# A change to a kernel

A Trainium2 kernel in Tile for eight cores. Each change is traced through the code before it is run; then its result is given, and at the end why.

## The inputs

From the reference program:

~~~python
D_MODEL = 1024
BATCH = 1
SEQ = 512
DEPTH = 1
EPS = 1e-6
CONV_CH = D_MODEL
CONV_K = 31
CONV_PAD = (CONV_K - 1) // 2
ATTN_HEADS = 8
ATTN_DH = 64
ATTN_QK = ATTN_HEADS * 2 * ATTN_DH
ATTN_V = ATTN_HEADS * 2 * ATTN_DH
Q_BLOCK = 128
SGU_WIDTH = D_MODEL
SGU_GROUPS = 8
SGU_GROUP_DIM = SGU_WIDTH // SGU_GROUPS
CHUNK = 128
N_BRANCH = 3
D_FF = 4 * D_MODEL
COL_SIZES = (CONV_CH, CONV_CH, ATTN_QK, ATTN_QK, ATTN_V, SGU_WIDTH, SGU_WIDTH, N_BRANCH * D_MODEL)
SPLITS = tuple(int(s) for s in np.cumsum(COL_SIZES)[:-1])
W_IN_COLS = int(sum(COL_SIZES))
kernel_name = "hybrid_conv_diffattn_sgu_encoder"
_first_inputs = setup_float32
_narrow_inputs = setup_float32
~~~

The reference program's inputs, by name, type and shape, before any split over the cores:

~~~text
x: bfloat16 [1, 512, 1024]
norm_mix_pre: bfloat16 [1, 1024]
norm_mix_post: bfloat16 [1, 1024]
w_in: bfloat16 [1, 1024, 10240]
b_gate: bfloat16 [1, 3072]
conv_w: bfloat16 [1, 31, 1024]
conv_b: bfloat16 [1, 1024]
conv_ln_g: bfloat16 [1, 1024]
conv_ln_b: bfloat16 [1, 1024]
lam_q1: bfloat16 [1, 64]
lam_k1: bfloat16 [1, 64]
lam_q2: bfloat16 [1, 64]
lam_k2: bfloat16 [1, 64]
subln_g: bfloat16 [1, 128]
sgu_ln_g: bfloat16 [1, 1024]
sgu_ln_b: bfloat16 [1, 1024]
sgu_w: bfloat16 [1, 8, 128, 128]
sgu_b: bfloat16 [1, 8, 128]
w_proj_conv: bfloat16 [1, 1024, 1024]
w_proj_attn: bfloat16 [1, 1024, 1024]
w_proj_sgu: bfloat16 [1, 1024, 1024]
w_out: bfloat16 [1, 1024, 1024]
norm_ffn_pre: bfloat16 [1, 1024]
norm_ffn_post: bfloat16 [1, 1024]
w_ffn_up: bfloat16 [1, 1024, 4096]
w_ffn_down: bfloat16 [1, 4096, 1024]
~~~

## The kernel

This version passes the check below.

~~~python
import math
import numpy as np
import ml_dtypes
import concourse.bass as bass
from concourse import mybir
BF = mybir.dt.bfloat16
F32 = mybir.dt.float32
I32 = mybir.dt.int32
ACT = mybir.ActivationFunctionType
ALU = mybir.AluOpType
AX = mybir.AxisListType
P = 128
D = 1024
T = 512
KT = 8
EPS = 1e-6
GROUPS = [list(range(8))]
ALL = ("core_a", "core_b", "hbm")
def input_shard_spec():
    return {
        "x": (None, ALL, None),
        "conv_w": (None, None, ALL),
        "conv_b": (None, ALL),
        "sgu_ln_g": (None, ALL),
        "sgu_ln_b": (None, ALL),
        "sgu_w": (None, ALL, None, None),
        "sgu_b": (None, ALL, None),
        "w_ffn_up": (None, None, ALL),
        "w_ffn_down": (None, ALL, None),
    }
def const_table():
    c = np.zeros((P, 576), np.float32)
    c[:, 0:128] = np.eye(128)
    for p in range(P):
        c[p, 128 + p // 4 * 4:132 + p // 4 * 4] = 1.0
        for q in range(4):
            c[p, 256 + 128 * (p % 16 // 8) + 32 * q + p % 8 * 4 + q] = 1.0
        c[p, 512 + p % 32] = 1.0
    for s in range(4):
        for kk in range(8):
            if 4 * kk + s < 31:
                c[4 * kk + s, 544 + 8 * s + kk] = 1.0
    return c.astype(ml_dtypes.bfloat16)
def kernel(tc, ins, outs):
    nc = tc.nc
    out = outs[0]
    pid_s = nc.sync.partition_id()
    pid_g = nc.gpsimd.partition_id()
    ctab = nc.inline_tensor(const_table(), name="ctab")
    slopes = np.array([8.0 * 2.0 ** -(h + 1) for h in range(8)], np.float32)
    stab = nc.inline_tensor(np.repeat(slopes[:, None], P, 1).copy(), name="stab")
    pool_cm = tc.sbuf_pool(name="sb", bufs=1)
    pool = pool_cm.__enter__()
    work_cm = tc.sbuf_pool(name="wk", bufs=2)
    work = work_cm.__enter__()
    ps_cm = tc.psum_pool(name="ps", bufs=8)
    psum = ps_cm.__enter__()
    ET = mybir.EngineType
    try:
        with tc.manual_schedule(engines={ET.PE, ET.Activation, ET.DVE, ET.SP}):
            body(tc, nc, ins, out, pid_s, pid_g, ctab, stab, pool, work, psum)
    finally:
        ps_cm.__exit__(None, None, None)
        work_cm.__exit__(None, None, None)
        pool_cm.__exit__(None, None, None)
def body(tc, nc, ins, out, pid_s, pid_g, ctab, stab, pool, work, psum):
    V, S, PE, G = nc.vector, nc.scalar, nc.tensor, nc.gpsimd
    def sb(shape, name, dt=BF, tag=None):
        return pool.tile(shape, dt, name=name, tag=tag or name)
    def wk(shape, tag, dt=BF):
        return work.tile(shape, dt, name=tag, tag=tag)
    def ps(shape=(P, 512), dt=F32):
        return psum.tile(list(shape), dt, name="b", tag="b")
    def exchange(dst, src, stream, **kw):
        with tc.collective(replica_groups=GROUPS, shared_outs=[dst], sems=1, stream=stream) as cc:
            inc = cc.remote_dma_broadcast_einops(dst, src, remote_sem=cc.sems[0], **kw)
            cc.wait_inc(cc.sems[0], inc, acquire=[dst])
    xo = sb([64, D], "xo")
    nc.sync.dma_start(out=xo[:], in_=ins["x"][0])
    cst = sb([P, 576], "cst")
    prow0 = sb([8, P], "prow0")
    prowB = sb([32, P], "prowB")
    prowA = sb([36, P], "prowA")
    slope = sb([P, 1], "slope", F32)
    ones = sb([P, 512], "ones")
    warm = sb([P, 1], "warm", F32)
    epsx = sb([P, 1], "epsx", F32)
    V.memset(epsx[:], EPS)
    V.memset(ones[:], 1.0)
    def rows(name):
        return ins[name][0].rearrange("(k p) -> k p", p=P)
    S.activation(out=warm[:], in_=epsx[:], func=ACT.Abs_reciprocal_sqrt)
    S.dma_start(out=cst[:, 0:128], in_=ctab[:, 0:128])
    S.dma_start(out=prow0[:], in_=rows("norm_mix_pre"))
    w_in = ins["w_in"][0].rearrange("(k p) (s c) -> p k s c", p=P, s=10)
    flow = []
    def after(d, other):
        tc.add_manual_dep(d.ins, other.ins.name,
                          mybir.DependencyInfo(mybir.DependencyClass.Sync, mybir.DependencyReason.DATA),
                          reason="short DMA queue")
    hold = []
    def bulk(out, in_, depth=4):
        d = nc.sync.dma_start(out=out, in_=in_)
        if hold:
            after(d, hold.pop())
        elif len(flow) >= depth:
            after(d, flow[-depth])
        flow.append(d)
    def load_win(name, slots, tag=None):
        t = sb([P, KT, len(slots), P], name, tag=tag)
        for j, s0 in enumerate(slots):
            for h in (slice(0, 4), slice(4, 8)):
                bulk(t[:, h, j, :], w_in[:, h, s0, bass.ds(pid_s * P, P)])
        return t
    w_qkv = load_win("w_qkv", (2, 3))
    ident = cst[:, 0:128]
    fold = cst[:, 128:256]
    def rsqrt(y, x, shape, n):
        t = wk(shape, n + "t", I32)
        yi = wk(shape, n + "y", I32)
        cur = yi[:].bitcast(F32)
        a = wk(shape, n + "a", F32)
        ops = [lambda: V.tensor_single_scalar(out=t[:], in_=x.bitcast(I32), scalar=1, op=ALU.logical_shift_right),
               lambda: V.tensor_scalar(out=yi[:], in0=t[:], scalar1=-1.0, scalar2=1597463007.0, op0=ALU.mult, op1=ALU.add)]
        for dst in (cur, y):
            ops += [lambda: V.tensor_tensor(out=a[:], in0=cur, in1=cur, op=ALU.mult),
                    lambda: V.scalar_tensor_tensor(out=a[:], in0=a[:], scalar=-0.5, in1=x, op0=ALU.mult, op1=ALU.mult),
                    lambda dst=dst: V.scalar_tensor_tensor(out=dst, in0=a[:], scalar=1.5, in1=cur, op0=ALU.add, op1=ALU.mult)]
        return ops
    def merge(*chains):
        chains = [list(c) for c in chains]
        while any(chains):
            for c in chains:
                if c:
                    c.pop(0)()
    dummy = ps()
    def spin(n):
        for k in range(n):
            PE.matmul(dummy[:], lhsT=ones[:, 0:128], rhs=ones[:], start=True, stop=True)
    spin(6)
    ssx = sb([64, 2], "ssx", F32)
    rx = sb([64, 1], "rx", F32)
    dgx = sb([64, 64], "dgx")
    pp0 = sb([P, 8], "pp0", F32)
    cuts = (0, 2, 4, 8)
    def pieces(t):
        v = t[:].rearrange("p a b f -> p (a b f)")
        return [v[:, 512 * c0:512 * c1].rearrange("p (r k f) -> p r k f", r=8, f=64) for c0, c1 in zip(cuts, cuts[1:])]
    j1 = wk([P, 512], "sm1")
    V.tensor_tensor_reduce(out=j1[0:64, :], in0=xo[:, 0:512], in1=xo[:, 0:512], scale=1.0, scalar=0.0,
                           op0=ALU.mult, op1=ALU.add, accum_out=ssx[:, 0:1])
    j0 = wk([P, 512], "sm0")
    S.activation(out=j0[0:64, :], in_=xo[:, 512:D], func=ACT.Square, accum_out=ssx[:, 1:2])
    V.tensor_tensor(out=ssx[:, 0:1], in0=ssx[:, 0:1], in1=ssx[:, 1:2], op=ALU.add)
    S.activation(out=rx[:], in_=ssx[:, 0:1], func=ACT.Abs_reciprocal_sqrt, scale=1.0 / D, bias=epsx[0:64, :])
    pp_ps = ps((P, 8), BF)
    PE.transpose(pp_ps[:, :], prow0[:], ident[0:8, 0:8])
    V.tensor_scalar(out=dgx[:], in0=ident[0:64, 0:64], scalar1=rx[:], scalar2=None, op0=ALU.mult)
    V.tensor_copy(out=pp0[:], in_=pp_ps[:])
    h_ps = ps((P, 8, 64))
    for k in range(KT):
        PE.matmul(h_ps[:, k, :], lhsT=xo[:, k * P:(k + 1) * P], rhs=dgx[:], start=True, stop=True)
    spin(5)
    hx = sb([P, 8, 64], "hx")
    hTb = sb([P, 8, 8, 64], "hT", tag="t8a")
    hT = pieces(hTb)
    for i in range(3):
        r = slice(cuts[i], cuts[i + 1])
        hold[:] = [V.tensor_tensor(out=hx[:, r, :], in0=h_ps[:, r, :],
                                   in1=pp0[:, r].unsqueeze(2).to_broadcast([P, cuts[i + 1] - cuts[i], 64]), op=ALU.mult)]
        exchange(hT[i].rearrange("p r k f -> p r (k f)"), hx[:, r, :].rearrange("p k f -> p (k f)"), f"h{i}",
                 repeat="R p f -> S p R f")
    last_hx = hold[0]
    def hk(k):
        i = 0 if k < 2 else 1 if k < 4 else 2
        return hT[i][:, :, k - cuts[i], :]
    def o8(acc):
        return acc[:].rearrange("p (r t) -> p r t", r=8)
    w_zab = load_win("w_zab", (1, 0), tag="t4a")
    w_sv = load_win("w_sv", (6,))
    w_v = load_win("w_v", (4,))
    w_su = load_win("w_su", (5,))
    w_g = sb([P, KT, 3, P], "w_g")
    for h in range(4):
        r = slice(2 * h, 2 * h + 2)
        bulk(w_g[:, r].rearrange("p k j c -> p k (j c)"),
             ins["w_in"][0].rearrange("(k p) n -> p k n", p=P)[:, r, bass.ds(pid_s * 384 + 7168, 384)])
    lamv = sb([P, 4, 64], "lamv")
    after(G.dma_start(out=prowA[0:31, :], in_=ins["conv_w"][0]), last_hx)
    G.dma_start(out=prowA[31:32, :], in_=ins["conv_b"][:, :])
    G.dma_start(out=prowA[32:33, :], in_=ins["subln_g"][:, :])
    for j, n in enumerate(("lam_q1", "lam_k1", "lam_q2", "lam_k2")):
        G.dma_start(out=lamv[:, j, :], in_=ins[n][0].partition_broadcast(P))
    G.dma_start(out=slope[:], in_=stab[bass.ds(pid_g, 1), :].rearrange("a p -> p a"))
    G.dma_start(out=prowA[33:36, :], in_=ins["b_gate"][0, bass.ds(pid_g * 384, 384)].rearrange("(k p) -> k p", p=P))
    dist = sb([P, 896], "dist", F32)
    G.iota(dist[:], pattern=[[-1, 896]], base=384, channel_multiplier=1, allow_small_or_imprecise_dtypes=True)
    G.dma_start(out=cst[:, 128:576], in_=ctab[:, 128:576])
    sgw = sb([P, P], "sgw")
    G.dma_start(out=sgw[:], in_=ins["sgu_w"][0, 0])
    sgg = sb([P, P], "sgg")
    sgb = sb([P, P], "sgb")
    G.dma_start(out=sgg[:], in_=ins["sgu_ln_g"][0].partition_broadcast(P))
    G.dma_start(out=sgb[:], in_=ins["sgu_ln_b"][0].partition_broadcast(P))
    sbrow = sb([1, P], "sbrow")
    G.dma_start(out=sbrow[:], in_=ins["sgu_b"][0])
    G.dma_start(out=prowB[0:8, :], in_=rows("conv_ln_g"))
    G.dma_start(out=prowB[8:16, :], in_=rows("conv_ln_b"))
    G.dma_start(out=prowB[16:24, :], in_=rows("norm_mix_post"))
    G.dma_start(out=prowB[24:32, :], in_=rows("norm_ffn_pre"))
    def load_w(name, src, kt, n, tag=None, depth=4):
        t = sb([P, kt, n], name, tag=tag)
        v = src.rearrange("(k p) c -> p k c", p=P)
        for c in range(0, n, 512):
            for h in range(0, kt, 2):
                bulk(t[:, h:h + 2, c:c + 512], v[:, h:h + 2, c:c + 512], depth)
        return t
    wp_b = load_w("wp_b", ins["w_proj_attn"][0], KT, D)
    wp_c = load_w("wp_c", ins["w_proj_sgu"][0], KT, D)
    wp_a = load_w("wp_a", ins["w_proj_conv"][0], KT, D)
    w_out = load_w("w_out", ins["w_out"][0], KT, D)
    gpo = sb([P, 256], "gpo")
    gsrc = ins["norm_ffn_post"][0]
    nc.sync.dma_start(out=gpo[:], in_=bass.AP(tensor=gsrc.tensor, offset=gsrc.offset, ap=[[0, 32], [256, 4], [1, 256]]))
    w_up = load_w("w_up", ins["w_ffn_up"][0], KT, 512, tag="t8e")
    def tok_mm(acc, i, k, rhs):
        for u in range(2):
            PE.matmul(acc[64 * u:64 * u + 64, i, :], lhsT=hk(k)[:, 2 * i + u, :], rhs=rhs,
                      start=(k == 0), stop=(k == KT - 1), tile_position=(0, 64 * u))
    def zT(w, j):
        acc = ps()
        for k in range(KT):
            PE.matmul(o8(acc), lhsT=w[:, k, j, :], rhs=hk(k), start=(k == 0), stop=(k == KT - 1))
        return acc
    def ztok(w, j):
        acc = ps((P, 4, P))
        for i in range(4):
            for k in range(KT):
                tok_mm(acc, i, k, w[:, k, j, :])
        return acc
    qT = sb([P, T], "qT")
    kTn = sb([P, T], "kTn")
    zq, zk = ps(), ps()
    for i in range(3):
        for acc, j in ((zq, 0), (zk, 1)):
            for k in range(cuts[i], cuts[i + 1]):
                PE.matmul(o8(acc), lhsT=w_qkv[:, k, j, :], rhs=hk(k), start=(k == 0), stop=(k == KT - 1))
    S.activation(out=dist[:], in_=dist[:], func=ACT.Abs, scale=slope[:])
    S.activation(out=warm[:], in_=epsx[:], func=ACT.Exp)
    V.tensor_copy(out=qT[:], in_=zq[:])
    S.activation(out=kTn[:], in_=zk[:], func=ACT.Copy, scale=-1.0)
    pex = [[None, None] for _ in range(4)]
    dg = sb([P, 4, 2, P], "dg")
    zs = sb([P, 4, 2], "zs", F32)
    mx = sb([P, 4, 2], "mx", F32)
    def scores(i):
        c = 384 - i * P
        for j in range(2):
            sps = ps()
            PE.matmul(sps[:], lhsT=qT[64 * j:64 * j + 64, i * P:(i + 1) * P], rhs=kTn[64 * j:64 * j + 64, :],
                      start=True, stop=True)
            sm = wk([P, T], f"sm{j}", F32)
            V.tensor_tensor_reduce(out=sm[:], in0=sps[:], in1=dist[:, c:c + T], scale=0.125, scalar=3.0e38,
                                   op0=ALU.add, op1=ALU.min, accum_out=mx[:, i, j:j + 1])
            stage(2)
            pj = sb([P, T], f"pex{i}{j}", tag=f"e{2*i+j}")
            S.activation(out=pj[:], in_=sm[:], func=ACT.Exp, scale=-1.0, bias=mx[:, i, j:j + 1],
                         accum_out=zs[:, i, j:j + 1])
            pex[i][j] = pj
    pp = sb([P, 36], "pp", F32)
    ppB = sb([P, 32], "ppB", F32)
    dcv = sb([P, 31, 32], "dcv")
    def stage(n):
        for _ in range(n):
            if lam_steps:
                lam_steps.pop(0)()
    zb = ps()
    def zb_part(k0, k1):
        for k in range(k0, k1):
            PE.matmul(o8(zb), lhsT=w_zab[:, k, 0, :], rhs=hk(k), start=(k == 0), stop=(k == KT - 1))
    lam_init = 0.8 - 0.6 * math.exp(-0.3 * 0)
    lprod = sb([P, 2, 64], "lprod", F32)
    lsum = sb([P, 2], "lsum", F32)
    lexp = sb([P, 2], "lexp", F32)
    lw = sb([P, 8], "lw", F32)
    lam, iL, nlam, thr, epsL = (lw[:, j:j + 1] for j in (0, 1, 2, 3, 4))
    V.tensor_tensor(out=lprod[:], in0=lamv[:, 0:4:2, :], in1=lamv[:, 1:4:2, :], op=ALU.mult)
    V.tensor_reduce(out=lsum[:], in_=lprod[:], axis=AX.X, op=ALU.add)
    S.activation(out=lexp[:], in_=lsum[:], func=ACT.Exp)
    lam_steps = [
        lambda: V.tensor_tensor(out=lam, in0=lexp[:, 0:1], in1=lexp[:, 1:2], op=ALU.subtract),
        lambda: V.tensor_scalar(out=lam, in0=lam, scalar1=lam_init, scalar2=None, op0=ALU.add),
        lambda: V.tensor_scalar(out=nlam, in0=lam, scalar1=-1.0, scalar2=None, op0=ALU.mult),
        lambda: V.tensor_tensor(out=iL, in0=lam, in1=nlam, op=ALU.max),
        lambda: V.tensor_scalar(out=iL, in0=iL, scalar1=1.0, scalar2=None, op0=ALU.max),
        lambda: V.reciprocal(out=iL, in_=iL),
        lambda: V.tensor_tensor(out=nlam, in0=nlam, in1=iL, op=ALU.mult),
        lambda: V.tensor_scalar(out=thr, in0=iL, scalar1=1.8446743e19, scalar2=None, op0=ALU.mult),
        lambda: V.tensor_tensor(out=thr, in0=thr, in1=thr, op=ALU.mult),
        lambda: V.tensor_scalar(out=epsL, in0=iL, scalar1=iL, scalar2=EPS, op0=ALU.mult, op1=ALU.mult),
        lambda: V.tensor_scalar(out=epsL, in0=epsL, scalar1=1e-30, scalar2=None, op0=ALU.max),
    ]
    za = ps()
    def za_part(k0, k1):
        for k in range(k0, k1):
            PE.matmul(o8(za), lhsT=w_zab[:, k, 1, :], rhs=hk(k), start=(k == 0), stop=(k == KT - 1))
    zb_part(0, 4)
    ppa_ps = ps((P, 36), BF)
    PE.transpose(ppa_ps[:, :], prowA[:], ident[0:36, 0:36])
    V.tensor_copy(out=pp[:], in_=ppa_ps[:])
    ppw = sb([P, 31], "ppw")
    V.tensor_scalar(out=ppw[:], in0=ppa_ps[:, 0:31], scalar1=0.5, scalar2=None, op0=ALU.mult)
    G.tensor_tensor(out=dcv[:], in0=cst[:, 512:544].unsqueeze(1).to_broadcast([P, 31, 32]),
                    in1=ppw[:].unsqueeze(2).to_broadcast([P, 31, 32]), op=ALU.mult)
    scores(0)
    zb_part(4, 8)
    scores(1)
    tzb = sb([P, T], "tzb", F32)
    S.activation(out=tzb[:], in_=zb[:], func=ACT.Tanh, scale=0.5)
    za_part(0, 4)
    scores(2)
    za_part(4, 8)
    ap_ = sb([P, 544], "apad")
    G.memset(ap_[:, 0:16], 0.0)
    G.memset(ap_[:, 528:544], 0.0)
    scores(3)
    V.scalar_tensor_tensor(out=ap_[:, 16:528], in0=tzb[:], scalar=1.0, in1=za[:], op0=ALU.add, op1=ALU.mult)
    stage(20)
    svz = ztok(w_sv, 0)
    S.activation(out=warm[:], in_=epsx[:], func=ACT.Gelu)
    cgs = [ps() for _ in range(4)]
    for j in range(31):
        for g in range(4):
            c = j % 4
            PE.matmul(cgs[g][32 * c:32 * c + 32, :], lhsT=dcv[32 * g:32 * g + 32, j, :],
                      rhs=ap_[32 * g:32 * g + 32, 1 + j:513 + j], start=(j < 4), stop=(j >= 27),
                      tile_position=(32 * g, 32 * c))
    csb = sb([P, 4, T], "csb", tag="csb")
    def vz_part(i0, i1):
        for i in range(i0, i1):
            for k in range(KT):
                tok_mm(vz, i, k, w_v[:, k, 0, :])
    vv = sb([P, 4, P], "vv")
    nb = sb([P, 8], "nb", F32)
    sso = sb([P, 4], "sso", F32)
    rz = sb([P, 4, 2], "rz", F32)
    def diag(i):
        t = slice(i, i + 2)
        V.reciprocal(out=rz[:, t, :], in_=zs[:, t, :])
        V.tensor_tensor(out=rz[:, t, :], in0=rz[:, t, :], in1=lw[:, 1:3].unsqueeze(1).to_broadcast([P, 2, 2]), op=ALU.mult)
        for ii in (i, i + 1):
            for j in range(2):
                V.tensor_scalar(out=dg[:, ii, j, :], in0=ident, scalar1=rz[:, ii, j:j + 1], scalar2=None, op0=ALU.mult)
    def attend_t(i):
        at = ps((P, 4, P))
        for k in range(4):
            for j in range(2):
                PE.matmul(at[:, k, :], lhsT=pex[i][j][:, k * P:(k + 1) * P], rhs=dg[:, i, j, :],
                          start=(j == 0), stop=(j == 1))
        ats = sb([P, 4, P], f"ats{i % 3}")
        V.tensor_copy(out=ats[:], in_=at[:])
        return ats
    def attend_o(i, ats):
        o_ps = o_box[0]
        for k in range(4):
            PE.matmul(o_ps[:, i, :], lhsT=ats[:, k, :], rhs=vv[:, k, :], start=(k == 0), stop=(k == 3))
    def osq(i):
        j2 = wk([P, P], "junko")
        S.activation(out=j2[:], in_=o_box[0][:, i, :], func=ACT.Square, accum_out=sso[:, i:i + 1])
    gsv = sb([P, 4, P], "gsv")
    sgst = sb([P, 4, 2], "sgst", F32)
    def sv_gelu(i):
        S.activation(out=gsv[:, i, :], in_=svz[:, i, :], func=ACT.Gelu, accum_out=sgst[:, i, 0:1])
    def sv_sq(i):
        j3 = wk([P, P], "junks")
        V.tensor_tensor_reduce(out=j3[:], in0=gsv[:, i, :], in1=gsv[:, i, :], scale=1.0, scalar=0.0,
                               op0=ALU.mult, op1=ALU.add, accum_out=sgst[:, i, 1:2])
    bgh = sb([P, 3], "bgh", F32)
    V.tensor_scalar(out=bgh[:], in0=pp[:, 33:36], scalar1=0.5, scalar2=None, op0=ALU.mult)
    gT = sb([P, 3, T], "gT")
    tgs = {}
    def gate(g):
        gz = zT(w_g, g)
        tgs[g] = wk([P, T], "tg")
        S.activation(out=tgs[g][:], in_=gz[:], func=ACT.Tanh, scale=0.5, bias=bgh[:, g:g + 1])
    def gate_out(g):
        V.tensor_scalar(out=gT[:, g, :], in0=tgs[g][:], scalar1=0.5, scalar2=0.5, op0=ALU.mult, op1=ALU.add)
    def gate_mm(gz, g, k0, k1):
        for k in range(k0, k1):
            PE.matmul(o8(gz), lhsT=w_g[:, k, g, :], rhs=hk(k), start=(k == 0), stop=(k == KT - 1))
    def gate_act(gz, g):
        tgs[g] = wk([P, T], "tg")
        S.activation(out=tgs[g][:], in_=gz[:], func=ACT.Tanh, scale=0.5, bias=bgh[:, g:g + 1])
    o_box = []
    diag(0)
    def su_mm(k0, k1):
        for k in range(k0, k1):
            PE.matmul(o8(suz), lhsT=w_su[:, k, 0, :], rhs=hk(k), start=(k == 0), stop=(k == KT - 1))
    for i in range(4):
        sv_gelu(i)
    diag(2)
    a0 = attend_t(0)
    a1 = attend_t(1)
    vz = ps((P, 4, P))
    vz_part(0, 4)
    V.tensor_copy(out=csb[:, 0, :], in_=cgs[0][:])
    for g in (1, 2, 3):
        S.activation(out=csb[:, g, :], in_=cgs[g][:], func=ACT.Copy)
    S.activation(out=vv[:], in_=vz[:], func=ACT.Copy)
    for i in range(4):
        j3 = wk([P, P], "junks")
        S.activation(out=j3[:], in_=gsv[:, i, :], func=ACT.Square, accum_out=sgst[:, i, 1:2])
    sgall = sb([P, 8, 8], "sgall", F32)
    exchange(sgall[:], sgst[:].rearrange("p a b -> p (a b)"), "sg", repeat="R p f -> S p R f")
    a2 = attend_t(2)
    suz = ps()
    su_mm(0, 3)
    o_ps = ps((P, 4, P))
    o_box.append(o_ps)
    attend_o(0, a0)
    attend_o(1, a1)
    a3 = attend_t(3)
    cps = ps()
    for g in range(4):
        PE.matmul(cps[32 * g:32 * g + 32, :], lhsT=cst[:, 512:544], rhs=csb[:, g, :], start=True, stop=True,
                  tile_position=(0, 32 * g))
    cT = sb([P, T], "cT")
    S.activation(out=cT[:], in_=cps[:], func=ACT.Identity, bias=pp[:, 31:32])
    cA = sb([P, 8, 64], "cA")
    exchange(cA[:], cT[:].rearrange("p (s f) -> p s f", s=8), "cA", rearrange="R p S f -> S p R f")
    attend_o(2, a2)
    su_mm(3, 6)
    attend_o(3, a3)
    for i in range(4):
        osq(i)
    su_mm(6, 8)
    gu = sb([P, T], "gu")
    S.activation(out=gu[:], in_=suz[:], func=ACT.Gelu)
    S.activation(out=warm[:], in_=epsx[:], func=ACT.Abs_reciprocal_sqrt)
    gz0 = ps()
    gate_mm(gz0, 0, 0, 5)
    csq = sb([P, 8, 64], "csq")
    cst_ps = ps((P, 2, 64))
    cmu = sb([P, 64], "cmu", F32)
    cmub = sb([P, 64], "cmub")
    lngh = sb([P, 16], "lngh", F32)
    cmu2 = sb([P, 64], "cmu2", F32)
    cvar = sb([P, 64], "cvar", F32)
    cx = sb([P, 8, 64], "cx")
    crs = sb([P, 64], "crs")
    def csum(u, src):
        for k in range(KT):
            PE.matmul(cst_ps[:, u, :], lhsT=ones[:, 0:128], rhs=src[:, k, :], start=(k == 0), stop=(k == KT - 1))
    rn = sb([P, 8], "rn", F32)
    ro = sb([P, 4], "ro", F32)
    sst = sb([P, 8], "sst", F32)
    ssv = sst[:].rearrange("p (a b) -> p a b", b=2)
    mu = sb([P, 4], "mu", F32)
    mu2 = sb([P, 4], "mu2", F32)
    merge(
        [lambda: V.tensor_reduce(out=sst[:], in_=sgall[:].rearrange("p r f -> p f r"), axis=AX.X, op=ALU.add),
         lambda: V.tensor_scalar(out=mu[:], in0=ssv[:, :, 0], scalar1=1.0 / D, scalar2=None, op0=ALU.mult),
         lambda: V.tensor_tensor(out=mu2[:], in0=mu[:], in1=mu[:], op=ALU.mult),
         lambda: V.scalar_tensor_tensor(out=nb[:, 4:8], in0=ssv[:, :, 1], scalar=1.0 / D, in1=mu2[:],
                                        op0=ALU.mult, op1=ALU.subtract),
         lambda: V.tensor_scalar(out=nb[:, 4:8], in0=nb[:, 4:8], scalar1=0.0, scalar2=EPS, op0=ALU.max, op1=ALU.add)],
        [lambda: V.tensor_scalar(out=nb[:, 0:4], in0=sso[:], scalar1=1.0 / P, scalar2=epsL, op0=ALU.mult, op1=ALU.add),
         lambda: V.tensor_scalar(out=sso[:], in0=sso[:], scalar1=thr, scalar2=None, op0=ALU.is_lt)])
    S.activation(out=rn[:], in_=nb[:], func=ACT.Abs_reciprocal_sqrt)
    V.tensor_tensor(out=csq[:], in0=cA[:], in1=cA[:], op=ALU.mult)
    gate_mm(gz0, 0, 5, 8)
    csum(0, cA)
    csum(1, csq)
    V.tensor_tensor(out=ro[:], in0=rn[:, 0:4], in1=sso[:], op=ALU.mult)
    on = sb([P, 4, P], "on")
    for i in range(4):
        S.activation(out=on[:, i, :], in_=o_ps[:, i, :], func=ACT.Copy, scale=ro[:, i:i + 1])
    ppb_ps = ps((P, 32), BF)
    PE.transpose(ppb_ps[:, :], prowB[:], ident[0:32, 0:32])
    wt_ps = ps((P, P), BF)
    PE.transpose(wt_ps[:], sgw[:], ident)
    wsT = sb([P, P], "wsT")
    gvn = sb([P, 4, P], "gvn")
    def gvn_step(i):
        V.tensor_scalar(out=gvn[:, i, :], in0=gsv[:, i, :], scalar1=mu[:, i:i + 1], scalar2=rn[:, 4 + i:5 + i],
                        op0=ALU.subtract, op1=ALU.mult)
    merge(
        [lambda i=i: gvn_step(i) for i in range(4)]
        + [lambda: V.tensor_tensor(out=gvn[:], in0=gvn[:], in1=sgg[:].unsqueeze(1).to_broadcast([P, 4, P]), op=ALU.mult),
           lambda: V.tensor_tensor(out=gvn[:], in0=gvn[:], in1=sgb[:].unsqueeze(1).to_broadcast([P, 4, P]), op=ALU.add)],
        [lambda: V.tensor_scalar(out=cmu[:], in0=cst_ps[:, 0, :], scalar1=1.0 / D, scalar2=None, op0=ALU.mult),
         lambda: V.tensor_tensor(out=cmu2[:], in0=cmu[:], in1=cmu[:], op=ALU.mult),
         lambda: V.scalar_tensor_tensor(out=cvar[:], in0=cst_ps[:, 1, :], scalar=1.0 / D, in1=cmu2[:],
                                        op0=ALU.mult, op1=ALU.subtract),
         lambda: V.tensor_scalar(out=cvar[:], in0=cvar[:], scalar1=0.0, scalar2=EPS, op0=ALU.max, op1=ALU.add),
         lambda: V.tensor_copy(out=cmub[:], in_=cmu[:])])
    S.activation(out=wsT[:], in_=wt_ps[:], func=ACT.Copy)
    S.activation(out=ppB[:], in_=ppb_ps[:], func=ACT.Copy)
    S.activation(out=crs[:], in_=cvar[:], func=ACT.Abs_reciprocal_sqrt)
    S.activation(out=warm[:], in_=epsx[:], func=ACT.Tanh)
    gate_act(gz0, 0)
    def bk(t, n=8):
        return t[:].unsqueeze(1).to_broadcast([P, n, 64])
    def bf(ap, n=8):
        return ap.unsqueeze(2).to_broadcast([P, n, 64])
    gz1 = ps()
    gate_mm(gz1, 1, 0, 8)
    ot_ps = ps((P, T), BF)
    for i in range(4):
        PE.transpose(ot_ps[:, i * P:(i + 1) * P], on[:, i, :], ident)
    oT = sb([P, T], "oT")
    oA = sb([P, 8, 64], "oA")
    V.tensor_scalar(out=oT[:], in0=ot_ps[:], scalar1=pp[:, 32:33], scalar2=1.0 - lam_init, op0=ALU.mult, op1=ALU.mult)
    exchange(oA[:], oT[:].rearrange("p (s f) -> p s f", s=8), "oA", rearrange="R p S f -> S p R f")
    gz2 = ps()
    gate_mm(gz2, 2, 0, 2)
    gate_act(gz1, 1)
    mps = ps((P, 4, P))
    for i in range(4):
        PE.matmul(mps[:, i, :], lhsT=ones[0:1, 0:128], rhs=sbrow[:], start=True, stop=False)
        PE.matmul(mps[:, i, :], lhsT=gvn[:, i, :], rhs=wsT[:], start=False, stop=True)
    gate_mm(gz2, 2, 2, 8)
    gate_out(0)
    for h in range(2):
        r = slice(4 * h, 4 * h + 4)
        V.tensor_tensor(out=cx[:, r, :], in0=cA[:, r, :], in1=bk(cmub, 4), op=ALU.subtract)
    gate_out(1)
    sT = sb([P, T], "sT")
    V.tensor_tensor(out=sT[:], in0=mps[:].rearrange("p a b -> p (a b)"), in1=gu[:], op=ALU.mult)
    sA = sb([P, 8, 64], "sA")
    exchange(sA[:], sT[:].rearrange("p (s f) -> p s f", s=8), "sA", rearrange="R p S f -> S p R f")
    V.tensor_scalar(out=lngh[:], in0=ppB[:, 0:16], scalar1=0.5, scalar2=None, op0=ALU.mult)
    for h in range(2):
        r = slice(4 * h, 4 * h + 4)
        V.tensor_tensor(out=cx[:, r, :], in0=cx[:, r, :], in1=bk(crs, 4), op=ALU.mult)
    gate_act(gz2, 2)
    gate_out(2)
    gA = sb([P, 8, 3, 64], "gA")
    gAn = gA[:].rearrange("p r g f -> p (r g) f")
    exchange(gA[:], gT[:].rearrange("p g (s f) -> p g s f", s=8), "gA", rearrange="R p g S f -> S p R g f")
    cth = sb([P, 8, 64], "cth")
    aA = sb([P, 8, 64], "aA")
    for h in range(2):
        r = slice(4 * h, 4 * h + 4)
        for k in range(4 * h, 4 * h + 4):
            if k % 3 == 2:
                S.activation(out=cx[:, k, :], in_=cx[:, k, :], func=ACT.Identity, scale=lngh[:, k:k + 1],
                             bias=lngh[:, 8 + k:9 + k])
            else:
                V.tensor_scalar(out=cx[:, k, :], in0=cx[:, k, :], scalar1=lngh[:, k:k + 1], scalar2=lngh[:, 8 + k:9 + k],
                                op0=ALU.mult, op1=ALU.add)
        S.activation(out=cth[:, r, :], in_=cx[:, r, :], func=ACT.Tanh)
    for h in range(2):
        r = slice(4 * h, 4 * h + 4)
        V.scalar_tensor_tensor(out=aA[:, r, :], in0=cth[:, r, :], scalar=1.0, in1=cx[:, r, :], op0=ALU.add, op1=ALU.mult)
    S.activation(out=warm[:], in_=epsx[:], func=ACT.Abs_reciprocal_sqrt)
    def proj(w, act):
        acc = ps((P, 8, 64))
        for m in range(8):
            for k in range(KT):
                PE.matmul(acc[:, m, :], lhsT=w[:, k, m * P:(m + 1) * P], rhs=act[:, k, :],
                          start=(k == 0), stop=(k == KT - 1))
        return acc
    yb = proj(wp_b, oA)
    tb = sb([P, 8, 64], "tb", tag="e4")
    V.tensor_tensor(out=tb[:], in0=yb[:], in1=gAn[:, 8:16, :], op=ALU.mult)
    yc = proj(wp_c, sA)
    tcc = sb([P, 8, 64], "tcc", tag="e5")
    V.tensor_tensor(out=tcc[:], in0=yc[:], in1=gAn[:, 16:24, :], op=ALU.mult)
    V.tensor_tensor(out=tb[:], in0=tb[:], in1=tcc[:], op=ALU.add)
    xoT = sb([P, 8, 64], "xoT", tag="e7")
    xo_ps = ps((P, 8, 64), BF)
    for k in range(KT):
        PE.transpose(xo_ps[:, k, :], xo[:, k * P:(k + 1) * P], ident[0:64, 0:64])
    S.activation(out=xoT[:], in_=xo_ps[:], func=ACT.Copy)
    ta = sb([P, 8, 64], "ta", tag="e3")
    mixin = sb([P, 8, 64], "mixin", tag="e2")
    for h in range(2):
        acc = ps((P, 4, 64))
        for m in range(4):
            for k in range(KT):
                PE.matmul(acc[:, m, :], lhsT=wp_a[:, k, (4 * h + m) * P:(4 * h + m + 1) * P], rhs=aA[:, k, :],
                          start=(k == 0), stop=(k == KT - 1))
        r = slice(4 * h, 4 * h + 4)
        V.tensor_tensor(out=ta[:, r, :], in0=acc[:], in1=gAn[:, r, :], op=ALU.mult)
        V.tensor_tensor(out=mixin[:, r, :], in0=tb[:, r, :], in1=ta[:, r, :], op=ALU.add)
    xog = sb([P, 8, 64], "xog", tag="pex_x")
    V.tensor_tensor(out=xog[:], in0=xo_ps[:], in1=bf(ppB[:, 24:32]), op=ALU.mult)
    foldf = sb([P, P], "foldf", F32)
    V.tensor_copy(out=foldf[:], in_=fold)
    st = sb([P, 3], "st", F32)
    V.memset(st[:], 0.0)
    gpp = sb([P, 8], "gpp", F32)
    V.tensor_tensor(out=gpp[:], in0=ppB[:, 16:24], in1=ppB[:, 24:32], op=ALU.mult)
    msq = sb([P, 8, 64], "msq", tag="e0")
    gm = sb([P, 8, 64], "gm", tag="e1")
    gmg = sb([P, 8, 64], "gmg")
    accs = [ps((P, 4, 64)), ps((P, 4, 64))]
    def wo(m0, m1, k0, k1):
        for mm in range(m0, m1):
            for k in range(k0, k1):
                PE.matmul(accs[mm // 4][:, mm % 4, :], lhsT=w_out[:, k, mm * P:(mm + 1) * P], rhs=mixin[:, k, :],
                          start=(k == 0 and mm % 4 == 0), stop=(k == KT - 1 and mm % 4 == 3))
    wo(0, 8, 0, 4)
    for h in range(2):
        wo(4 * h, 4 * h + 4, 4, 8)
        r = slice(4 * h, 4 * h + 4)
        S.activation(out=msq[:, r, :], in_=accs[h][:], func=ACT.Square)
        V.tensor_tensor(out=gmg[:, r, :], in0=accs[h][:], in1=bf(gpp[:, 4 * h:4 * h + 4], 4), op=ALU.mult)
    r_ps = ps((P, 64))
    for k in range(KT):
        PE.matmul(r_ps[:], lhsT=ones[:, 0:128], rhs=msq[:, k, :], start=(k == 0), stop=(k == KT - 1))
    dummy = ps()
    for k in range(11):
        PE.matmul(dummy[:], lhsT=ones[:, 0:128], rhs=ones[:], start=True, stop=True)
    rm = sb([P, 64], "rm", F32)
    S.activation(out=rm[:], in_=r_ps[:], func=ACT.Abs_reciprocal_sqrt, scale=1.0 / D, bias=epsx[:])
    x1 = sb([P, 2, 64, 4], "x1", tag="e6")
    x1g = sb([P, 8, 64], "x1g")
    hAb = sb([P, 8, 8, 64], "hA", tag="t8c")
    hA = pieces(hAb)
    for h in range(3):
        r = slice(cuts[h], cuts[h + 1])
        V.tensor_tensor(out=x1g[:, r, :], in0=gmg[:, r, :], in1=bk(rm, cuts[h + 1] - cuts[h]), op=ALU.mult)
        hold[:] = [V.tensor_tensor(out=x1g[:, r, :], in0=x1g[:, r, :], in1=xog[:, r, :], op=ALU.add)]
        exchange(hA[h].rearrange("p r k f -> p r (k f)"), x1g[:, r, :].rearrange("p k f -> p (k f)"), f"x{h}",
                 repeat="R p f -> S p R f")
    w_dn = load_w("w_dn", ins["w_ffn_down"][0], 4, D, tag="t8b")
    for h in range(2):
        r = slice(4 * h, 4 * h + 4)
        V.tensor_tensor(out=gm[:, r, :], in0=accs[h][:], in1=bf(ppB[:, 16 + 4 * h:20 + 4 * h], 4), op=ALU.mult)
    V.tensor_tensor(out=gm[:], in0=gm[:], in1=bk(rm), op=ALU.mult)
    V.tensor_tensor(out=x1[:].rearrange("p kk t q -> p q kk t"), in0=gm[:].rearrange("p (q kk) t -> p q kk t", kk=2),
                    in1=xoT[:].rearrange("p (q kk) t -> p q kk t", kk=2), op=ALU.add)
    fT = sb([P, 4, 4, 8, 16], "fT", tag="t4a")
    ups = [ps() for _ in range(4)]
    def up(f, h):
        for k in range(cuts[h], cuts[h + 1]):
            PE.matmul(ups[f][:].rearrange("p (r t) -> p r t", r=8), lhsT=w_up[:, k, f * P:(f + 1) * P],
                      rhs=hA[h][:, :, k - cuts[h], :], start=(k == 0), stop=(k == KT - 1))
    for h in range(2):
        for f in range(4):
            up(f, h)
    for f in range(4):
        up(f, 2)
        rl = wk([P, T], "rl")
        S.activation(out=rl[:], in_=ups[f][:], func=ACT.Relu)
        rv = rl[:].rearrange("p (s t i) -> p s t i", s=8, t=4)
        V.tensor_tensor(out=fT[:, f].rearrange("p t s i -> p s t i"), in0=rv, in1=rv, op=ALU.mult)
    np_ = (P, 64, 64)
    toks = (slice(0, 2), slice(2, 3), slice(3, 4))
    x1t = sb([P, 3, 256], "x1t", F32, tag="dist")
    x1_ps = ps((P, 3, 256), BF)
    for u in range(3):
        for kk in range(2):
            PE.transpose(x1_ps[0:np_[u], u, kk * P:(kk + 1) * P],
                         x1[:, kk, 16 * toks[u].start:16 * toks[u].stop, :].rearrange("p j q -> p (j q)"), ident)
    V.tensor_copy(out=x1t[:, 0, :], in_=x1_ps[:, 0, :])
    V.tensor_copy(out=x1t[0:64, 1:3, :], in_=x1_ps[0:64, 1:3, :])
    for u in range(3):
        j4 = wk([P, 256], "junk4")
        S.activation(out=j4[0:np_[u], :], in_=x1t[0:np_[u], u, :], func=ACT.Square, accum_out=st[0:np_[u], u:u + 1])
    partb = sb([P, 4, D], "part", tag="t8a")
    fAb = sb([P, 4, D], "fA", tag="t8e")
    rA0 = sb([P, 8, 256], "rA0", tag="t8d")
    rAb = sb([64, 2, 8, 256], "rAb", tag="t8c")
    rA = (rA0[:], rAb[:, 0], rAb[:, 1])
    veps = sb([P, 3], "veps", F32)
    accd = {}
    def mms(t, dh, f0, f1):
        if f0 == 0:
            accd[t, dh] = ps()
        for f in range(f0, f1):
            lhs = fT[:, f, t].rearrange("p s i -> p (s i)")
            PE.matmul(accd[t, dh][:], lhsT=lhs, rhs=w_dn[:, f, dh * 512:dh * 512 + 512], start=(f == 0), stop=(f == 3))
    def evac(t, dh):
        dst, src = partb[:, t, dh * 512:dh * 512 + 512], accd[t, dh]
        if t == 3 and dh == 1:
            S.activation(out=dst[:, 0:256], in_=src[:, 0:256], func=ACT.Copy)
            V.tensor_copy(out=dst[:, 256:512], in_=src[:, 256:512])
        elif dh == 0:
            S.activation(out=dst, in_=src[:], func=ACT.Copy)
        else:
            V.tensor_copy(out=dst, in_=src[:])
    def send(u):
        exchange(fAb[:, toks[u], :], partb[:, toks[u], :], f"f{u}", rearrange="R (S i) t f -> S (R i) t f")
    ovA = out[0].rearrange("(r a j) (q f) -> a (j q) r f", r=8, a=2, q=4)
    ovB = out[0].rearrange("(r a j) (q f) -> a (j q) r f", r=8, a=4, q=4)
    ov = (ovA[0], ovB[2], ovB[3])
    def final(u):
        n = np_[u]
        f_ps = ps((P, 256))
        for q in range(4):
            for c in range(n // 32):
                PE.matmul(f_ps[32 * c:32 * c + 32, :], lhsT=cst[:, 256 + 128 * (c % 2) + 32 * q:288 + 128 * (c % 2) + 32 * q],
                          rhs=fAb[:, toks[u].start + c // 2, q * 256:q * 256 + 256], start=(q == 0), stop=(q == 3),
                          tile_position=(0, 32 * c))
        fs = wk([P, 1], "fs", F32)
        j5 = wk([P, 256], "junk5")
        S.activation(out=j5[0:n, :], in_=f_ps[0:n, :], func=ACT.Square, accum_out=fs[0:n, :])
        tmp = wk([P, 256], "tmpf", F32)
        V.tensor_tensor(out=tmp[0:n, :], in0=f_ps[0:n, :], in1=gpo[0:n, :], op=ALU.mult)
        m_ps = ps((P, 1))
        PE.matmul(m_ps[0:n, :], lhsT=foldf[0:n, 0:n], rhs=fs[0:n, :], start=True, stop=True)
        fac = wk([P, 1], "fac", F32)
        S.activation(out=fac[0:n, :], in_=m_ps[0:n, :], func=ACT.Abs_reciprocal_sqrt, scale=1.0 / D, bias=veps[0:n, u:u + 1])
        res = sb([P, 256], f"res{u}")
        V.scalar_tensor_tensor(out=res[0:n, :], in0=tmp[0:n, :], scalar=fac[0:n, :], in1=x1t[0:n, u, :],
                               op0=ALU.mult, op1=ALU.add)
        exchange(rA[u], res[0:n, :], f"r{u}", repeat="R p f -> S p R f")
        nc.sync.dma_start(out=ov[u], in_=rA[u])
    for n in range(4):
        mms(n // 2, n % 2, 0, 3)
    for n in range(4):
        mms(n // 2, n % 2, 3, 4)
        evac(n // 2, n % 2)
    send(0)
    v_ps = ps((P, 3))
    PE.matmul(v_ps[:], lhsT=foldf[:], rhs=st[:], start=True, stop=True)
    V.tensor_scalar(out=veps[:], in0=v_ps[:], scalar1=1.0 / D, scalar2=EPS, op0=ALU.mult, op1=ALU.add)
    V.tensor_tensor(out=veps[:], in0=veps[:], in1=veps[:], op=ALU.mult)
    V.tensor_scalar(out=veps[:], in0=veps[:], scalar1=EPS, scalar2=None, op0=ALU.mult)
    for t in (2, 3):
        for dh in range(2):
            mms(t, dh, 0, 4)
            evac(t, dh)
        send(t - 1)
    for u in range(3):
        final(u)
~~~

## The check

Each version is built for the chip and then run in the instruction-level simulator with its race detector on. The run must end, and the outputs must be finite and agree with the reference within bounds. A version can fail by a data race, a semaphore race, a deadlock, NaN or inf, wrong values, a read of memory that it has not written, or a refusal by the build. The simulator fills memory that was never written with NaN and refuses most reads of bytes that still belong to an earlier tile. Tile gives a tile its slot at its first write; tiles of one tag take their slots in the order in which the code first writes them, while other ready work may be reordered; a deadlock over slots is found when the kernel is built.

## Change 1, to the kernel above

~~~diff
--- before.py
+++ after.py
@@ -113,6 +113,8 @@
                 bulk(t[:, h, j, :], w_in[:, h, s0, bass.ds(pid_s * P, P)])
         return t
     w_qkv = load_win("w_qkv", (2, 3))
+    dist = sb([P, 896], "dist", F32)
+    G.iota(dist[:], pattern=[[-1, 896]], base=384, channel_multiplier=1, allow_small_or_imprecise_dtypes=True)
     ident = cst[:, 0:128]
     fold = cst[:, 128:256]
     def rsqrt(y, x, shape, n):
@@ -185,29 +187,29 @@
         r = slice(2 * h, 2 * h + 2)
         bulk(w_g[:, r].rearrange("p k j c -> p k (j c)"),
              ins["w_in"][0].rearrange("(k p) n -> p k n", p=P)[:, r, bass.ds(pid_s * 384 + 7168, 384)])
+    def gload(out, in_):
+        after(G.dma_start(out=out, in_=in_), last_hx)
     lamv = sb([P, 4, 64], "lamv")
-    after(G.dma_start(out=prowA[0:31, :], in_=ins["conv_w"][0]), last_hx)
-    G.dma_start(out=prowA[31:32, :], in_=ins["conv_b"][:, :])
-    G.dma_start(out=prowA[32:33, :], in_=ins["subln_g"][:, :])
+    gload(out=prowA[0:31, :], in_=ins["conv_w"][0])
+    gload(out=prowA[31:32, :], in_=ins["conv_b"][:, :])
+    gload(out=prowA[32:33, :], in_=ins["subln_g"][:, :])
     for j, n in enumerate(("lam_q1", "lam_k1", "lam_q2", "lam_k2")):
-        G.dma_start(out=lamv[:, j, :], in_=ins[n][0].partition_broadcast(P))
-    G.dma_start(out=slope[:], in_=stab[bass.ds(pid_g, 1), :].rearrange("a p -> p a"))
-    G.dma_start(out=prowA[33:36, :], in_=ins["b_gate"][0, bass.ds(pid_g * 384, 384)].rearrange("(k p) -> k p", p=P))
-    dist = sb([P, 896], "dist", F32)
-    G.iota(dist[:], pattern=[[-1, 896]], base=384, channel_multiplier=1, allow_small_or_imprecise_dtypes=True)
-    G.dma_start(out=cst[:, 128:576], in_=ctab[:, 128:576])
+        gload(out=lamv[:, j, :], in_=ins[n][0].partition_broadcast(P))
+    gload(out=slope[:], in_=stab[bass.ds(pid_g, 1), :].rearrange("a p -> p a"))
+    gload(out=prowA[33:36, :], in_=ins["b_gate"][0, bass.ds(pid_g * 384, 384)].rearrange("(k p) -> k p", p=P))
+    gload(out=cst[:, 128:576], in_=ctab[:, 128:576])
     sgw = sb([P, P], "sgw")
-    G.dma_start(out=sgw[:], in_=ins["sgu_w"][0, 0])
+    gload(out=sgw[:], in_=ins["sgu_w"][0, 0])
     sgg = sb([P, P], "sgg")
     sgb = sb([P, P], "sgb")
-    G.dma_start(out=sgg[:], in_=ins["sgu_ln_g"][0].partition_broadcast(P))
-    G.dma_start(out=sgb[:], in_=ins["sgu_ln_b"][0].partition_broadcast(P))
+    gload(out=sgg[:], in_=ins["sgu_ln_g"][0].partition_broadcast(P))
+    gload(out=sgb[:], in_=ins["sgu_ln_b"][0].partition_broadcast(P))
     sbrow = sb([1, P], "sbrow")
-    G.dma_start(out=sbrow[:], in_=ins["sgu_b"][0])
-    G.dma_start(out=prowB[0:8, :], in_=rows("conv_ln_g"))
-    G.dma_start(out=prowB[8:16, :], in_=rows("conv_ln_b"))
-    G.dma_start(out=prowB[16:24, :], in_=rows("norm_mix_post"))
-    G.dma_start(out=prowB[24:32, :], in_=rows("norm_ffn_pre"))
+    gload(out=sbrow[:], in_=ins["sgu_b"][0])
+    gload(out=prowB[0:8, :], in_=rows("conv_ln_g"))
+    gload(out=prowB[8:16, :], in_=rows("conv_ln_b"))
+    gload(out=prowB[16:24, :], in_=rows("norm_mix_post"))
+    gload(out=prowB[24:32, :], in_=rows("norm_ffn_pre"))
     def load_w(name, src, kt, n, tag=None, depth=4):
         t = sb([P, kt, n], name, tag=tag)
         v = src.rearrange("(k p) c -> p k c", p=P)
~~~

### Trace

**Step 1. The hunks.**
- Hunk 1 puts `dist = sb([P, 896], "dist", F32)` and `G.iota(dist[:], ...)` right after `w_qkv`. It touches pool tag `dist` (896 × 4 = 3584 bytes per partition) and the GpSimd stream.
- Hunk 2a adds `gload(out, in_)`, which issues `G.dma_start` and calls `after(..., last_hx)`.
- Hunk 2b routes the `prowA`, `lamv`, `slope`, `cst[:, 128:576]`, `sgw`, `sgg`, `sgb`, `sbrow` and `prowB` loads through `gload`. Previously only the first `prowA` load had that edge.
- Hunk 2c removes the old `dist` tile and iota. Shapes, sources and destinations of the loads are the same on both sides.

**Step 2. Names.** `after` is defined before `bulk`, earlier in the code than `gload`. `last_hx = hold[0]` is set directly after the three-trip exchange loop, also earlier. At trip i=0 `hold[:]` is the list with the op on `hx[:, 0:2, :]`, at i=1 the one on `2:4`, at i=2 the one on `4:8`. No `bulk` call runs between trips, so `hold` is not popped inside the loop and `hold[0]` is the trip-2 instruction. The first `bulk` of `w_zab` pops the list, but `last_hx` keeps its own reference. The parameter `out` of `gload` hides the kernel's `out` only inside that function. All calls pass `out=` and `in_=` by keyword. Names resolve.

**Step 3. Is `dist` written before it is read, and by whom?** The writer is the iota: pattern `[[-1, 896]]`, base 384, channel multiplier 1, so element (p, c) is 384 + p − c. It is the same text as before. The first reader is `S.activation(out=dist[:], in_=dist[:], func=ACT.Abs, scale=slope[:])`, long after the new place. Between the new place and the old one no line names `dist`, so no access changes its order against another access to that tile. Scores then read `dist[:, c:c + T]` with c = 384, 256, 128, 0; the largest end is 896, in bounds. Tile tracks the read after write from iota to the activation across engines. The values are the same.

**Step 4. Does the earlier first write disturb a slot?** Tag `dist` in pool `sb` has bufs=1. Its other user is `x1t = sb([P, 3, 256], "x1t", F32, tag="dist")`, 3072 bytes, first written after the FFN up stage by `V.tensor_copy(out=x1t[:, 0, :], ...)`. The order of first writes is still `dist`, then `x1t`. The last reader of `dist` is the `tensor_tensor_reduce` of `scores(3)`, earlier on the same Vector stream than that copy. The slot's release depends on instructions that precede the copy, so no slot cycle arises. The pool footprint is the same set of tags at the same sizes.

**Step 5. Is the iota legal, and what are its neighbours on GpSimd?** It writes SBUF fp32 from the GpSimd engine; the Trainium skill's GPSIMD page lists `iota` as work for that engine and says each core works on its own 16 partitions. It reads no tensor, so the page's hazard of one core reading what another core wrote has no reader here. Its later neighbours in code order are whatever the exchanges place there and the `gload` DMAs. None reads or writes `dist`. The next Pool compute, `G.tensor_tensor(out=dcv[:], ...)`, reads `cst[:, 512:544]` and `ppw`, not `dist`.

**Step 6. Can the added edges form a cycle?** This is the main suspicion: every load now waits for `last_hx`, so does `last_hx` need any of them? The chain back from `last_hx` is:
- `h_ps`, from matmuls on `xo` and `dgx`;
- `dgx`, from `ident[0:64, 0:64]` and `rx`;
- `rx`, from `ssx` and `epsx`;
- `pp0`, from the transpose of `prow0` with `ident[0:8, 0:8]`.

`xo` comes from `nc.sync.dma_start`. `cst[:, 0:128]` and `prow0` come from `S.dma_start`, outside `gload`. `ident` is `cst[:, 0:128]`; the gload writes `cst[:, 128:576]`, disjoint columns. Even if dependency tracking were coarse over the tile, the edge would run from the earlier reads of `ident` to the later load, the same direction as the new edge. No gload destination appears in the chain.

**Step 7. Queue order against the edges.** Vector is a manually scheduled engine. In code order it runs the three `hx` products, and only later the readers of loads: `lprod` from `lamv`, `pp` from the transpose of `prowA`, and the scores. So Vector reaches `last_hx` without waiting on a gload. PE before it holds the spins, the `pp_ps` transpose and eight `h_ps` matmuls, none needing a gload. ScalarE before it needs `epsx`, `xo` and `ssx`, and issues its own DMAs.

GpSimd is not in the `engines=` set, so a gload might be placed ahead of exchange work. Suppose a gload sits before the send of trip 0: it stalls the stream until `last_hx`. Does `last_hx` wait on that send? The send reads `hx[:, 0:2, :]`; `last_hx` writes `hx[:, 4:8, :]` and reads `h_ps` and `pp0`. The three slices 0:2, 2:4 and 4:8 do not overlap. Whole-tile tracking would run into the question in the earlier version too, since the first `prowA` load already carried that edge after the same exchanges. That last remark alone closes nothing; the disjoint slices do.

**Step 8. Across cores.** Each core's sends of `h0` to `h2` depend on its own `hx`, which needs no receipt from a peer. A gload delayed to `last_hx` delays only the local core. The receive wait sits on `hT`, read by `hk(k)` matmuls, after `last_hx` in data order. No cross-core loop closes.

**Step 9. Every delayed reader.**
- `slope` is read by the Abs activation, so the activation waits for that load.
- `prowA` is filled by pieces 0:31, 31:32, 32:33 and 33:36: 36 rows, all before `PE.transpose(ppa_ps[:, :], prowA[:], ident[0:36, 0:36])`.
- `lamv` has four pieces j = 0..3, all before `lprod`.
- `prowB` rows 0:8, 8:16, 16:24, 24:32 total 32, before the `ppb_ps` transpose.
- `cst[:, 128:576]` precedes `dcv`, the `cps` matmuls, `foldf` and `final`.
- `sgw`, `sgg`, `sgb` and `sbrow` precede the SGU part.

Each is a tile read after a tile write, for which Tile generates the semaphores.

**Step 10. Semaphores.** The added edges are `DependencyClass.Sync` from a Vector instruction to Pool-issued DMAs. The Trainium skill's DMA page says any wait happens on the issuing sequencer before dispatch, so such a wait is an ordinary one on GpSimd. The edge only adds ordering; no increment or wait is removed. `after` already serves the same producer and consumer engines. How the builder merges repeated waits is not printed.

**Step 11. Weighing.** Nothing found reads early, reorders a writer or closes a loop. The riskiest new arrangement is that every GpSimd load is held on `last_hx`; it closes on `S.dma_start(out=cst[:, 0:128], in_=ctab[:, 0:128])` and `S.dma_start(out=prow0[:], in_=rows("norm_mix_pre"))`, which feed `last_hx` outside the held loads. For the moved iota, the Abs activation after it is the first reader. The forecast is a pass, with a small residue for scheduling of the GpSimd stream that the printed lines do not show.

Verdict before the run: it passes the check (chance of passing: 94 in 100).

### Result

The version passed the check.

## Why change 1 passed

A near version read memory that it had not written, or went out of bounds:

~~~text
concourse.bass_interp.WorkerFailure: Worker process crashed during simulation: 1 (exit code 1), 2 (exit code 1), 3 (exit code 1), 4 (exit code 1), 5 (exit code 1), 6 (exit code 1), 7 (exit code 1), 8 (exit code 1)
Worker 1 raised RuntimeError: Attempt to read data for sbuf tensor cst_111 (id: 7) accessed memory that's uninitialized
(The other workers' errors are in this exception's `raised`, and on stderr.)
~~~

From that version to this one:

~~~diff
--- before.py
+++ after.py
@@ -198,4 +198,5 @@
     gload(out=slope[:], in_=stab[bass.ds(pid_g, 1), :].rearrange("a p -> p a"))
     gload(out=prowA[33:36, :], in_=ins["b_gate"][0, bass.ds(pid_g * 384, 384)].rearrange("(k p) -> k p", p=P))
+    gload(out=cst[:, 128:576], in_=ctab[:, 128:576])
     sgw = sb([P, P], "sgw")
     gload(out=sgw[:], in_=ins["sgu_w"][0, 0])
~~~

The change rewrites a run of `G.dma_start` calls as `gload` and moves the iota, so it could most easily break by losing one load. The line that holds is `gload(out=cst[:, 128:576], in_=ctab[:, 128:576])`: the other write to `cst`, `S.dma_start(out=cst[:, 0:128], in_=ctab[:, 0:128])`, stops at column 128.

The near version lacks exactly that line, and its message reports a read of uninitialized memory in `cst_111`. Columns 128 to 575 then have no writer, while `dcv` and the `cps` matmuls read `cst[:, 512:544]`, `foldf` copies `fold = cst[:, 128:256]`, and `final` reads columns from 256. The message names the tensor but no reader; `G.tensor_tensor(out=dcv[:], ...)` is first in code order and so likely. The rule, that each column read needs an earlier write, comes from the check and the message.

The added waits close no loop, by the code: `last_hx` needs `h_ps`, `dgx` and `pp0`, which come from `xo`, `prow0` and `cst[:, 0:128]`, none of them loaded through `gload`. The iota keeps its text, and no line between its two places names `dist`.

On a chip. No chip run of this version is shown, and a pass in the simulator leaves that open.

The trace in hindsight. The forecast was right. Step 9 decided the load count, listing `cst[:, 128:576]` before `dcv`, the `cps` matmuls, `foldf` and `final`; step 6 decided the added waits.

Step 8 is false in "read by `hk(k)` matmuls, after `last_hx` in data order". `last_hx` makes only `hx[:, 4:8, :]`; for k = 0 to 3 `hk(k)` reads pieces fed by `hx[:, 0:2, :]` and `hx[:, 2:4, :]`, so only k = 4 to 7 follow it by data. Its "delays only the local core" is too strong as well: the held load of `cst[:, 128:576]` feeds `dcv` and through it `cT`, which the `cA` exchange sends to every core, so a late load can make the peers wait. The conclusion stands, since `last_hx` reads no `hT` and nothing else that a peer sends: a delay can spread, but no loop closes.

Step 7's placement of GpSimd work and step 10's merging of waits rested on unprinted builder behaviour. The pass settles both for this build in the simulator.

To carry over. When a run of loads is rewritten through a helper, match every old load to a new one by destination rows and columns, especially where one tile is filled by separate loads on different queues. Then check that the instruction the helper waits on needs none of those loads.
